# A change to a kernel

A Trainium2 kernel in raw Bass. Each change is traced through the code before it is run; then its result is given, and at the end why.

## The inputs

From the reference program:

~~~python
D_MODEL = 1024
BATCH = 1
SEQ = 512
DEPTH = 1
GRID_W = 64
CTX_LEN = 256
RET_HEADS = 4
RET_W = D_MODEL // 2
RET_HEAD_DIM = RET_W // RET_HEADS
MLSTM_HEADS = 4
MLSTM_W = D_MODEL // 2
MLSTM_HEAD_DIM = MLSTM_W // MLSTM_HEADS
MIX_W = RET_W + MLSTM_W
GATE_COLS = 4 * MLSTM_HEADS
IN_COLS = 4 * RET_W + 4 * MLSTM_W + GATE_COLS
CONV_W = 3
CHUNK = 128
ROPE_BASE = 10000.0
N_EXPERTS = 64
TOP_K = 8
N_GROUPS = 8
TOPK_GROUPS = 4
EXPERT_FF = 256
SHARED_FF = 256
ROUTED_SCALE = 2.5
EXPERT_BLOCK = 128
N_MOD = 6
EPS = 1e-6
kernel_name = 'hybrid_retention_mlstm_moe_dit_block'
_drawn_inputs = setup_inputs
def setup_inputs(seed: int = 0) -> dict:
    key = jax.random.key(seed)
    ks = jax.random.split(key, 24)
    f32 = jnp.float32
    def nrm(k, shape, scale):
        return jax.random.normal(k, shape, f32) * scale
    D = D_MODEL
    decay_base = jnp.asarray(np.log(-np.log(1.0 - 2.0 ** (-5.0 - np.arange(RET_HEADS)))), dtype=f32)
    fb = jnp.linspace(3.0, 6.0, MLSTM_HEADS, dtype=f32)
    zb = jnp.zeros((MLSTM_HEADS,), f32)
    gate_base = jnp.stack([zb, fb, zb, fb])
    return {
        'x': nrm(ks[0], (BATCH, SEQ, D), 1.0),
        'c': nrm(ks[1], (BATCH, D), 1.0),
        'ctx': nrm(ks[2], (BATCH, CTX_LEN, D), 1.0),
        'c_ctx': nrm(ks[3], (D,), 1.0),
        'w_mod': nrm(ks[4], (DEPTH, D, N_MOD * D), D ** -0.5),
        'b_mod': nrm(ks[5], (DEPTH, N_MOD * D), 0.02),
        'norm_g': 1.0 + nrm(ks[6], (DEPTH, 4, D), 0.05),
        'w_in': nrm(ks[7], (DEPTH, D, IN_COLS), D ** -0.5),
        'ret_log_decay': decay_base[None, None, :] + nrm(ks[8], (DEPTH, 2, RET_HEADS), 0.1),
        'ret_norm_g': 1.0 + nrm(ks[9], (DEPTH, RET_W), 0.05),
        'mlstm_conv_w': nrm(ks[10], (DEPTH, CONV_W, 2 * MLSTM_W), CONV_W ** -0.5),
        'mlstm_conv_b': nrm(ks[11], (DEPTH, 2 * MLSTM_W), 0.02),
        'mlstm_gate_b': gate_base[None] + nrm(ks[12], (DEPTH, 4, MLSTM_HEADS), 0.1),
        'mlstm_norm_g': 1.0 + nrm(ks[13], (DEPTH, MLSTM_W), 0.05),
        'w_out': nrm(ks[14], (DEPTH, MIX_W, D), MIX_W ** -0.5),
        'w_router': nrm(ks[15], (DEPTH, D, N_EXPERTS), D ** -0.5),
        'router_bias': nrm(ks[16], (DEPTH, N_EXPERTS), 0.01),
        'w_gate': nrm(ks[17], (DEPTH, N_EXPERTS, D, EXPERT_FF), D ** -0.5),
        'w_up': nrm(ks[18], (DEPTH, N_EXPERTS, D, EXPERT_FF), D ** -0.5),
        'w_down': nrm(ks[19], (DEPTH, N_EXPERTS, EXPERT_FF, D), EXPERT_FF ** -0.5),
        'ws_gate': nrm(ks[20], (DEPTH, D, SHARED_FF), D ** -0.5),
        'ws_up': nrm(ks[21], (DEPTH, D, SHARED_FF), D ** -0.5),
        'ws_down': nrm(ks[22], (DEPTH, SHARED_FF, D), SHARED_FF ** -0.5),
    }
def setup_inputs(seed=0):
    import zlib
    import numpy as np
    out = dict(_drawn_inputs(seed))
    spreads = {}
    factors = {'mlstm_conv_b': 6.794}
    for name, (base, spread) in spreads.items():
        noise = np.random.default_rng([zlib.crc32(name.encode()), seed]).standard_normal(out[name].shape)
        drawn = base * np.exp(spread * noise) if base else spread * noise
        out[name] = jnp.asarray(drawn.astype(out[name].dtype))
    for name, factor in factors.items():
        out[name] = (out[name] * factor).astype(out[name].dtype)
    return out
~~~

## The kernel

This version passes the check below. Parts that the changes do not touch are left out, as marked.

~~~python
from contextlib import ExitStack
import numpy as np
import concourse.bass as bass
from concourse import mybir
F32 = mybir.dt.float32
I32 = mybir.dt.int32
U32 = mybir.dt.uint32
ALU = mybir.AluOpType
ACT = mybir.ActivationFunctionType
AX = mybir.AxisListType
P = 128
D = 1024
KD = D // P
SEQ, CTX = 512, 256
TL, TC = SEQ // P, CTX // P
H = 4
HD = 128
W = H * HD
CHUNKS = TL + TC
# ... lines 20 to 37 left out
for _name, _n in [("ident", P), ("iota", P), ("iota64", P), ("ones", P), ("le", P), ("lt", P), ("relp", P), ("reln", P),
# ... lines 39 to 43 left out
def constants():
# ... lines 45 to 53 left out
    put("ones", 1.0)
# ... lines 55 to 61 left out
    put("p", p)
    put("rp", P - 1 - p)
    put("p1", p + 1)
    put("rp1", P - p)
    put("trash", TRASH + 1 + p)
    put("half", (p >= 64) - 2.0)
    put("slot", p % U * 3)
    put("tok1", p + 1 + P * np.arange(TL)[None, :])
    put("eps", EPS)
    sel = np.zeros((P, H, P), np.float32)
    for h in range(H):
        sel[h, h] = 1.0
    put("sel", sel.reshape(P, -1))
    quarter = HD // 4
    freqs = np.float32(10000.0) ** (-np.arange(quarter, dtype=np.float32) / np.float32(quarter))
    tok = np.arange(SEQ)
    ang = np.concatenate([(tok // GRID_W).astype(np.float32)[:, None] * freqs,
                          (tok % GRID_W).astype(np.float32)[:, None] * freqs], -1).astype(np.float32)
    lay = lambda a: a.reshape(TL, P, 64).transpose(1, 0, 2).reshape(P, -1)
    put("cos", lay(np.cos(ang)))
    put("sin", lay(np.sin(ang)))
    return c
def project_jobs():
    jobs = [("vec", None, 0)]
    jobs += [("mod1", s, s) for s in range(4)]
    jobs += [("modT", None, 0)]
    for k in range(KD):
# ... lines 89 to 113 stand in the diff
NSLOT = 3
NBANK = 6
MOD_TILES = 4
def build(nc, t, out, upto=5):
    ctx = ExitStack()
    with ctx:
        def sb(name, shape, dt=F32):
            return ctx.enter_context(nc.sbuf_tensor(name, shape, dt))
        def sem(name):
            return ctx.enter_context(nc.semaphore(name))
        h_dram = nc.dram_tensor("h_rows", (SEQ, D), F32, kind="Internal").ap()
        y_dram = nc.dram_tensor("y_rows", (SEQ + P, D), F32, kind="Internal").ap()
        m_dram = nc.dram_tensor("mod_rows", (4, D), F32, kind="Internal").ap()
        CT = sb("CT", [P, NCONST])
        X = sb("X", [P, TL, D])
        RING = sb("RING", [P, U * 6144])
        PR = sb("PR", [P, 24600])
        ST = sb("ST", [P, 2056])
        DM = sb("DM", [P, H, P])
        VECT = sb("VECT", [P, 72])
        MODS = sb("MODS", [P, P])
        CC = sb("CC", [P, 2 * (KD - 1) + 32])
        MM = sb("MM", [P, 2, 16])
        MODA = sb("MODA", [P, 2, KD])
        SS = sb("SS", [P, 6])
        RST = sb("RST", [P, 6])
        WG = sb("WG", [P, KD, 16])
        GT = sb("GT", [P, CHUNKS, 16])
        COL = sb("COL", [P, 12, 16])
# ... lines 143 to 154 left out
        def const(name, rows=P):
            a, b = CONST[name]
            return CT[0:rows, a:b]
# ... lines 158 to 163 left out
        ident = const("ident")
        cos = const("cos").rearrange("p (t d) -> p t d", t=TL)
        sin = const("sin").rearrange("p (t d) -> p t d", t=TL)
        sel = const("sel").rearrange("p (h m) -> p h m", h=H)
        BLI = CT[0:1, CONST["sel"][0]:CONST["sel"][0] + 4 * LIST + NE + 2].bitcast(I32)
        slots = [ring(s * 4096, 4096).rearrange("p (k n) -> p k n", k=KD) for s in range(NSLOT)]
        HT = ring(12288, 4096).rearrange("p (k n) -> p k n", k=KD)
        HTC = ring(16384, 2048).rearrange("p (k n) -> p k n", k=KD)
        RK = heads(pr(0, 2048))
        RV = heads(pr(2048, 2048))
        MQT = pr(4096, 2048).rearrange("p (h n) -> p h n", h=H)
        MKT = pr(6144, 2048).rearrange("p (h n) -> p h n", h=H)
        MK = heads(pr(8192, 2048))
        RQT = pr(10240, 2048).rearrange("p (h n) -> p h n", h=H)
        RKT = pr(12288, 2048).rearrange("p (h n) -> p h n", h=H)
        MV = heads(pr(14336, 2064), 129)
        RKC = heads(pr(16400, 1024))
        RVC = heads(pr(17424, 1024))
        MVC = heads(pr(18448, 1032), 129)
        MKC = heads(pr(19480, 1024))
        RG = pr(20504, 2048).rearrange("p (t n) -> p t n", t=TL)
        MO = pr(22552, 2048).rearrange("p (t n) -> p t n", t=TL)
        MKTC = pr(10240, 1024).rearrange("p (h n) -> p h n", h=H)
        XN = pr(12288, 6144).rearrange("p (t n) -> p t n", t=6)
        XC = pr(4096, 2048).rearrange("p (t n) -> p t n", t=TC)
        VEC = MODS[0:72, :]
# ... lines 190 to 195 stand in the diff
        last_of_slab = {s: n for n, (_, s, _) in enumerate(jobs) if s is not None}
        w_mod_v = t["w_mod"][0].rearrange("(k p) n -> p k n", p=P)
        w_in_v = t["w_in"][0].rearrange("(k p) n -> p k n", p=P)
        ld_const, ld_vec, ld_x, ld_xc, ld_wg = (sem(n) for n in ("ld_const", "ld_vec", "ld_x", "ld_xc", "ld_wg"))
        slab_ld = [sem(f"slab_ld{s}") for s in range(NSLOT + 1)]
        def slab(n):
            if n == NSLOT:
                return HT, slab_ld[NSLOT], 16
            slot = n % NSLOT
            return slots[slot], slab_ld[slot], 16 * (n // NSLOT + (slot > 0 or n == 0))
        ps_full = sem("ps_full")
        ps_free = [sem(f"ps_free{b}") for b in range(NBANK)]
        cc_ok, ss_ok, std_ok, xn_ok, moda_ok, silu_ok, rope_own = (sem(n) for n in (
# ... lines 209 to 215 stand in the diff
            ins.then_inc(s, 1)
            eng.wait_ge(s, count[0])
        dve_n, act_n, pool_n = [0], [0], [0]
        def evacuated(eng, n):
            eng.wait_ge(ps_free[n % NBANK], n // NBANK + 1)
        def hT_tile(i, k):
            return HT[:, k, i * P:(i + 1) * P] if i < TL else HTC[:, k, (i - TL) * P:(i - TL + 1) * P]
        def decay_tmp(n):
            return TMP1[:, n % 2, 0:P]
        with nc.Block() as block:
            @block.sync
            def _(sp):
                for name, rows, at_row in (("c", 8, 0), ("c_ctx", 8, 8), ("norm0", 8, 16), ("bmod0", 16, 24),
                                           ("conv_w", 24, 40), ("conv_b", 8, 64)):
                    src = {"c": t["c"][0, :], "c_ctx": t["c_ctx"], "norm0": t["norm_g"][0, 0, :],
                           "bmod0": t["b_mod"][0, 0:2048], "conv_w": t["mlstm_conv_w"][0].rearrange("a n -> (a n)"),
                           "conv_b": t["mlstm_conv_b"][0]}[name]
                    sp.dma_start(VEC[at_row:at_row + rows, :], src.rearrange("(r n) -> r n", n=P)).then_inc(ld_vec, 16)
                sp.dma_start(CT[:, :], t["consts"]).then_inc(ld_const, 16)
                for n in range(SLABS):
                    place, loaded, _ = slab(n)
                    if n > NSLOT:
                        sp.wait_ge(ps_full, last_of_slab[n - NSLOT] + 1)
                    if n in IN_SLABS:
                        src = w_in_v[:, :, IN_SLABS[n]:IN_SLABS[n] + 512]
                    else:
                        m = n if n < 4 else 4 + (n - 5) // 2
                        src = w_mod_v[:, :, m * 512:(m + 1) * 512]
                    sp.dma_start(place, src).then_inc(loaded, 16)
            @block.gpsimd
            def _(pool):
                nc.gpsimd.memset(CC[:, 2 * KD:], 0.0).then_inc(cc_zero, 1)
# ... lines 248 to 251 left out
            def _(act):
# ... lines 253 to 260 left out
                for i in range(TC):
                    nc.scalar.activation(XN[:, TL + i, :], XC[:, i, :], ACT.Square, accum_out=SS[:, TL + i:TL + i + 1]).then_inc(ss_ok, 1)
                evacuated(act, 0)
                nc.scalar.activation(CC[:, 0:2 * KD].rearrange("p (k s) -> p s k", s=2), VECT[:, 0:16].rearrange("p (s k) -> p s k", s=2),
                                     ACT.Silu).then_inc(cc_ok, 1)
                act.wait_ge(ss_ok, 6)
                act.wait_ge(ld_const, 16)
                nc.scalar.activation(RST[:, :], SS[:, :], ACT.Sqrt, bias=const("eps"), scale=1.0 / D).then_inc(std_ok, 1)
# ... lines 269 to 273 left out
                for h in range(H):
                    for d, rel in enumerate(("relp", "reln")):
# ... lines 276 to 278 left out
                        nc.scalar.activation(decay_tmp(n), const(rel), ACT.Exp, scale=LG[:, d * 4 + h:d * 4 + h + 1]).then_inc(em_ok, 1)
                n_silu = 0
                for n, (what, _, i) in enumerate(jobs):
                    bank = n % NBANK
                    full = PS[:, bank, :]
# ... lines 284 to 288 left out
                    if what in ("rq", "xcT") or what == "rk" and i < TL:
                        continue
                    if what in ("mk", "mkc", "mq"):
                        evacuated(act, n)
                        dst = {"mk": MKT[:, i, :], "mkc": MKTC[:, i, :], "mq": MQT[:, i, :]}[what]
                        nc.scalar.activation(dst, ACC[:, n_silu % 2, 0:(CTX if what == "mkc" else SEQ)], ACT.Silu).then_inc(silu_ok, 1)
                        n_silu += 1
                        continue
                    act.wait_ge(ps_full, n + 1)
                    if what == "mod1":
                        ins = nc.scalar.copy(MODROW[:, i], full[:, 0:P])
                    elif what == "xT":
                        ins = nc.scalar.activation(HT[:, i, :], full, ACT.Identity, bias=MM[:, 0, i:i + 1], scale=MODA[:, 0, i:i + 1])
                    elif what == "gate":
                        ins = nc.scalar.copy(GT[:, :, :].rearrange("p c n -> p (c n)"), full[:, 0:96])
                    elif what in ("mv", "rv", "rk"):
                        lat, cx = {"mv": (MV, MVC), "rv": (RV, RVC), "rk": (RK, RKC)}[what]
                        dst = lat[:, i] if i < TL else cx[:, i - TL]
                        ins = nc.scalar.copy(dst[:, :, 0:HD], full.rearrange("p (h d) -> p h d", h=H))
                    elif what == "mkT":
                        dst = MK[:, i] if i < TL else MKC[:, i - TL]
                        ins = nc.scalar.copy(dst, full.rearrange("p (h d) -> p h d", h=H))
                    elif what in ("rkT", "rqT"):
                        dst = (RKT if what == "rkT" else RQT)[:, :, i * P:(i + 1) * P]
                        ins = nc.scalar.copy(dst, full.rearrange("p (h d) -> p h d", h=H))
                    elif what == "rg":
                        ins = nc.scalar.activation(RG[:, i, :], full, ACT.Silu)
# ... lines 316 to 329 stand in the diff
                def o(ins):
                    own(dve, dve_own, dve_n, ins)
                dve.wait_ge(ps_full, 1)
                nc.vector.tensor_copy(VECT[:, :], PS[:, 0, 0:72]).then_inc(ps_free[0], 1)
                evacuated(dve, 0)
                dve.wait_ge(ld_const, 16)
                dve.wait_ge(act_own, 2)
                for a, (f, b) in enumerate((("rp", "p"), ("p1", "rp1"))):
                    nc.vector.tensor_scalar(RARG[:, a, 0:4], LG[:, 0:4], const(f), None, ALU.mult)
                    nc.vector.tensor_scalar(RARG[:, a, 4:8], LG[:, 4:8], const(b), None, ALU.mult)
                nc.vector.tensor_scalar(RARG[:, 2, :], LG[:, :], float(P), None, ALU.mult).then_inc(rarg_ok, 1)
                dve.wait_ge(rdec_ok, 1)
                o(nc.vector.tensor_scalar(RDEC[:, 1, :], RDEC[:, 1, :], SCALE, None, ALU.mult))
                for h in range(H):
                    for d, mask in enumerate(("le", "ge")):
                        n = 2 * h + d
                        dve.wait_ge(em_ok, n + 1)
                        if d == 0:
                            ins = nc.vector.scalar_tensor_tensor(out=DM[:, h, :], in0=decay_tmp(n), scalar=SCALE, in1=const(mask), op0=ALU.mult, op1=ALU.mult)
                        else:
                            o(nc.vector.scalar_tensor_tensor(out=decay_tmp(n), in0=decay_tmp(n), scalar=SCALE, in1=const(mask), op0=ALU.mult, op1=ALU.mult))
                            ins = nc.vector.tensor_tensor(DM[:, h, :], DM[:, h, :], decay_tmp(n), ALU.add)
                        ins.then_inc(em_used, 1)
                        dve.wait_ge(em_used, n + 1)
                dve.wait_ge(std_ok, 1)
                o(nc.vector.reciprocal(RST[:, :], RST[:, :]))
                for i in range(6):
# ... lines 357 to 365 stand in the diff
                        bmod = VECT[:, 24:40].unsqueeze(1).to_broadcast([P, 2, 16])
                        ng0 = VECT[:, 16:24].unsqueeze(1).to_broadcast([P, 2, KD])
                        nc.vector.tensor_tensor(MM[:, :, :], mt, bmod, ALU.add).then_inc(ps_free[bank], 1)
                        evacuated(dve, n)
                        nc.vector.scalar_tensor_tensor(out=MODA[:, :, :], in0=MM[:, :, 8:16], scalar=1.0, in1=ng0,
                                                       op0=ALU.add, op1=ALU.mult).then_inc(moda_ok, 1)
                    elif what == "xcT":
                        if i == 0:
                            dve.wait_ge(moda_ok, 1)
                        dve.wait_ge(ps_full, n + 1)
                        nc.vector.tensor_scalar(HTC[:, i, :], full[:, 0:CTX], MODA[:, 1, i:i + 1], MM[:, 1, i:i + 1],
                                                ALU.mult, ALU.add).then_inc(ps_free[bank], 1)
                    elif what in ("mk", "mkc", "mq"):
                        dve.wait_ge(ps_full, n + 1)
                        N = CTX if what == "mkc" else SEQ
                        f = (0 if what == "mq" else H) + i
                        w = [VECT[:, 40 + 8 * j + f:41 + 8 * j + f] for j in range(3)]
                        acc = ACC[:, n_conv % 2, 0:N]
                        if n_conv >= 2:
                            dve.wait_ge(silu_ok, n_conv - 1)
                        o(nc.vector.tensor_scalar(acc, full[:, 0:N], w[1], VECT[:, 64 + f:65 + f], ALU.mult, ALU.add))
                        o(nc.vector.scalar_tensor_tensor(out=acc[:, 1:N], in0=full[:, 0:N - 1], scalar=w[0], in1=acc[:, 1:N], op0=ALU.mult, op1=ALU.add))
                        nc.vector.scalar_tensor_tensor(out=acc[:, 0:N - 1], in0=full[:, 1:N], scalar=w[2], in1=acc[:, 0:N - 1],
                                                       op0=ALU.mult, op1=ALU.add).then_inc(ps_free[bank], 1)
                        n_conv += 1
                    elif what == "rq" or what == "rk" and i < TL:
                        dve.wait_ge(ps_full, n + 1)
                        ph = full.rearrange("p (h s d) -> p h s d", h=H, s=2)
                        cs, sn = (a[:, i, :].unsqueeze(1).to_broadcast([P, H, 64]) for a in (cos, sin))
                        if what == "rk":
                            dst = RK[:, i]
                        else:
                            if i >= 2:
                                dve.wait_ge(ps_full, at["rqT", i - 2] + 1)
                            dst = RQS[:, i % 2, :].rearrange("p (h d) -> p h d", h=H)
                        a, b = (TMP1[:, j, :].rearrange("p (h s d) -> p h s d", h=H, s=2) for j in range(2))
                        for s in range(2):
                            nc.vector.tensor_tensor(a[:, :, s, :], ph[:, :, s, :], cs, ALU.mult)
                            nc.vector.tensor_tensor(b[:, :, s, :], ph[:, :, 1 - s, :], sn, ALU.mult).then_inc(rope_own, 1)
                        dve.wait_ge(rope_own, 2 * n_rope + 2)
                        nc.vector.tensor_tensor(dst[:, :, 0:64], a[:, :, 0, :], b[:, :, 0, :], ALU.subtract)
                        nc.vector.tensor_tensor(dst[:, :, 64:128], a[:, :, 1, :], b[:, :, 1, :], ALU.add).then_inc(ps_free[bank], 1)
                        n_rope += 1
                        evacuated(dve, n)
            @block.tensor
            def _(pe):
                pe.wait_ge(ld_const, 16)
                pe.wait_ge(ld_vec, 16 * 6)
                for n, (what, s, i) in enumerate(jobs):
                    bank = n % NBANK
                    full = PS[:, bank, :]
                    if n >= NBANK:
                        pe.wait_ge(ps_free[bank], n // NBANK)
                    if s is not None:
                        w, loaded, count = slab(s)
# ... lines 421 to 427 stand in the diff
                            vectors = CC[:, 2 * k:2 * k + 32]
                            for g in range(MOD_TILES):
                                last = nc.tensor.matmul(full[g * 32:(g + 1) * 32, 0:P], vectors, w[:, k, g * P:(g + 1) * P],
                                                        start=k == 0, stop=k == KD - 1)
                    elif what == "modT":
                        for s1 in range(4):
                            evacuated(pe, at["mod1", s1])
                        for s1 in range(4):
                            last = nc.tensor.transpose(full[:, s1 * P:(s1 + 1) * P], MODROW[:, s1], ident)
                    elif what in ("xT", "xcT"):
                        pe.wait_ge(xn_ok, 6)
                        for c in range(TL if what == "xT" else TC):
                            src = XN[:, c if what == "xT" else TL + c, i * P:(i + 1) * P]
                            last = nc.tensor.transpose(full[:, c * P:(c + 1) * P], src, ident)
                    elif what in ("mk", "mkc", "mq"):
                        evacuated(pe, at["xT", KD - 1])
                        evacuated(pe, at["xcT", KD - 1])
                        h = HTC if what == "mkc" else HT
                        N = CTX if what == "mkc" else SEQ
                        for k in range(KD):
                            last = nc.tensor.matmul(full[:, 0:N], w[:, k, i * HD:(i + 1) * HD], h[:, k, :], start=k == 0, stop=k == KD - 1)
                    elif what == "gate":
                        pe.wait_ge(ld_wg, 16)
                        for c in range(TL + TC):
                            for k in range(KD):
                                last = nc.tensor.matmul(full[:, c * 16:(c + 1) * 16], hT_tile(c, k), WG[:, k, :], start=k == 0, stop=k == KD - 1)
                    elif what == "mkT":
                        pe.wait_ge(silu_ok, 2 * H)
                        src = MKT[:, :, i * P:(i + 1) * P] if i < TL else MKTC[:, :, (i - TL) * P:(i - TL + 1) * P]
                        for h in range(H):
                            last = nc.tensor.transpose(full[:, h * HD:(h + 1) * HD], src[:, h, :], ident)
                    elif what in ("rkT", "rqT"):
                        evacuated(pe, at[what[:2], i])
                        src = RK[:, i] if what == "rkT" else RQS[:, i % 2, :].rearrange("p (h d) -> p h d", h=H)
                        for h in range(H):
                            last = nc.tensor.transpose(full[:, h * HD:(h + 1) * HD], src[:, h, :], ident)
                    else:
                        for k in range(KD):
                            last = nc.tensor.matmul(full, hT_tile(i, k), w[:, k, :], start=k == 0, stop=k == KD - 1)
# ... lines 467 to 471 left out
        def chunk_of(n):
            s, d = divmod(n, 2)
            if s < TC:
                return False, (s if d == 0 else TC - 1 - s)
            return True, (s - TC if d == 0 else TL - 1 - (s - TC))
        def pos_of(n):
            lat, c = chunk_of(n)
            return TC + c if lat else c
        KINDS = {
            "all": list(range(UNITS)),
            "lat": [n for n in range(UNITS) if n // 2 >= TC],
            "intra": [n for n in range(UNITS) if TC <= n // 2 < TC + TL // 2],
# ... lines 484 to 519 left out
        ld_gb, gT_full, gT_out, rows_ok, nl_ok, exp_ok, tt_ok, tt_zero = (sem(n) for n in (
            "ld_gb", "gT_full", "gT_out", "rows_ok", "nl_ok", "exp_ok", "tt_ok", "tt_zero"))
        ld_wo, ld_gain, gated = sem("ld_wo"), sem("ld_gain"), sem("gated")
        col_full, col_ok, dpb_full, dpb_ok = (sem(n) for n in ("col_full", "col_ok", "dpb_full", "dpb_ok"))
        r_sc, r_out, r_in, r_st, m_qk, m_a, m_num, m_in, m_st = (sem("pe_" + n) for n in (
            "r_sc", "r_out", "r_in", "r_st", "m_qk", "m_a", "m_num", "m_in", "m_st"))
        pt_ok, or_ok, s_ok, z_ok, pt2_ok, nd_ok, c_ok, om_ok = (sem("dve_" + n) for n in (
            "pt", "or", "s", "z", "pt2", "nd", "c", "om"))
        ro_ok, kd_ok, e_ok, kw_ok, ti_ok = (sem("act_" + n) for n in ("ro", "kd", "e", "kw", "ti"))
        with nc.Block() as block:
            @block.sync
            def _(sp):
# ... lines 532 to 536 left out
                sp.wait_ge(kw_ok, 2 * TC)
                sp.wait_ge(m_st, 2 * TC)
# ... lines 539 to 548 left out
            def _(act):
                for g in range(CHUNKS):
                    pos = TC + g if g < TL else g - TL
                    act.wait_ge(gT_full, g + 1)
                    nc.scalar.copy(GR[:, :, pos * P:(pos + 1) * P],
# ... lines 554 to 556 left out
                nc.scalar.activation(LF, LF, ACT.Ln, bias=const("ones", 4)[:, 0:1]).then_inc(nl_ok, 1)
                act.wait_ge(tt_zero, 1)
                act.wait_ge(rows_ok, 2)
                nc.scalar.copy(TTd[0:4], AR).then_inc(exp_ok, 1)
# ... lines 561 to 568 left out
                for n in range(UNITS):
# ... lines 570 to 577 left out
                    if lat:
                        act.wait_ge(z_ok, upto_unit("lat", n))
                        nc.scalar.activation(ZE, ZE, ACT.Exp, scale=-1.0).then_inc(e_ok, 1)
                        if n in KINDS["intra"]:
                            act.wait_ge(r_out, upto_unit("intra", n))
                            nc.scalar.copy(OR[:, c], PS[:, 1, :].rearrange("p (h n) -> p h n", h=H)).then_inc(ro_ok, 1)
# ... lines 584 to 597 left out
            def _(dve):
                def o(ins):
                    own(dve, dve_own, dve_n, ins)
# ... lines 601 to 603 left out
                for d in range(2):
                    o(nc.vector.tensor_scalar(ZF[:, d], GR[:, 2 * d + 1], GB[:, 2 * d + 1:2 * d + 2], None, ALU.add))
# ... lines 606 to 611 left out
                for n in range(UNITS):
                    last = nc.vector.tensor_tensor_scan(row(BB, n % 2, pos_of(n)), const("ones", 4), row(LF, n % 2, pos_of(n)), 0.0,
                                                        op0=ALU.mult, op1=ALU.add)
                o(last)
                for d in range(2):
                    last = nc.vector.scalar_tensor_tensor(out=AR[:, d], in0=GR[:, 2 * d], scalar=GB[:, 2 * d:2 * d + 1], in1=BB[:, d],
                                                          op0=ALU.add, op1=ALU.subtract)
                last.then_inc(rows_ok, 1)
                dve.wait_ge(rows_ok, 2)
                for s in range(STEPS):
# ... lines 622 to 626 left out
                    for d in range(2):
                        n = 2 * s + d
                        end = pos_of(n) * P + (P - 1 if d == 0 else 0)
                        nc.vector.tensor_tensor(MST[:, d, s + 1:s + 2], BB[:, d, end:end + 1], AA[:, d, end:end + 1], ALU.add)
                        ins = nc.vector.tensor_tensor(DPE[:, n:n + 1], MST[:, d, s:s + 1], AA[:, d, end:end + 1], ALU.subtract)
                    o(ins)
                nc.vector.tensor_tensor(W3, BB, AA, ALU.add).then_inc(rows_ok, 1)
# ... lines 634 to 643 left out
                for b in range(3):
                    dve.wait_ge(col_full, b + 1)
                    src = PS[:, b, :].rearrange("p (n q m) -> p n q m", n=4, q=4)[:, :, :, 0:4]
                    dst = COL[:, 4 * b:4 * b + 4, :].rearrange("p n (q m) -> p n q m", q=4)
                    o(nc.vector.tensor_copy(dst, src))
# ... lines 649 to 653 left out
                def masks(n):
                    neg = const("negf" if n % 2 == 0 else "negb")
# ... lines 656 to 665 left out
                for n in range(UNITS):
                    lat, c = chunk_of(n)
                    s, d = divmod(n, 2)
                    if lat:
# ... lines 670 to 672 left out
                        for h in range(H):
                            ins = nc.vector.scalar_tensor_tensor(out=OR[:, c, h], in0=PS[:, 2, h * P:(h + 1) * P],
                                                                 scalar=RDEC[:, 1, 4 * d + h:4 * d + h + 1], in1=OR[:, c, h],
                                                                 op0=ALU.mult, op1=ALU.add)
                        ins.then_inc(or_ok, 1)
                    if n in KINDS["state"]:
# ... lines 679 to 684 left out
                        else:
                            for h in range(H):
                                ins = nc.vector.scalar_tensor_tensor(out=SR[:, d, h], in0=SR[:, d, h], scalar=RDEC[:, 2, 4 * d + h:4 * d + h + 1],
                                                                     in1=kv[:, h], op0=ALU.mult, op1=ALU.add)
                        ins.then_inc(s_ok, 1)
                        wait(dve, s_ok, upto_unit("state", n))
                    if lat:
# ... lines 692 to 698 left out
                        nc.vector.tensor_tensor(ND.rearrange("p (a n) -> p a n", a=2), PS[:, 6:8, 0:258], TI, ALU.add).then_inc(nd_ok, 1)
# ... lines 700 to 704 left out
                        for h in range(H):
                            if n in KINDS["intra"]:
                                ins = nc.vector.tensor_scalar(OM[:, c, h], ND4[:, h, 0:HD], DEN[:, 4 + h:5 + h], None, ALU.mult)
                            else:
                                ins = nc.vector.scalar_tensor_tensor(out=OM[:, c, h], in0=ND4[:, h, 0:HD], scalar=DEN[:, 4 + h:5 + h],
                                                                     in1=OM[:, c, h], op0=ALU.mult, op1=ALU.add)
# ... lines 711 to 714 left out
                    if n in KINDS["state"]:
# ... lines 716 to 721 left out
                        else:
                            for h in range(H):
                                ins = nc.vector.scalar_tensor_tensor(out=SM[:, d, h], in0=SM[:, d, h], scalar=DPB[:, h, n:n + 1],
                                                                     in1=kv[:, h // 2, h % 2], op0=ALU.mult, op1=ALU.add)
# ... lines 726 to 855 left out
        BLF = pr(19456, 6 * LIST, 1).rearrange("p (a n) -> p a n", a=6)
        ld_wr, ld_sh, ld_bc, ld_fold, ld_rb = (sem("ld_" + n) for n in ("wr", "sh", "bc", "fold", "rb"))
        bn_ok, sd_ok, yn_ok, yT_full, yT_out, z_full, z_out, sq_ok, x1_ok, sq2_ok, hp_ok, h_st, h_st2, hT_full, hT_out = (sem("c_" + n) for n in (
            "bn", "sd", "yn", "yTf", "yTo", "zf", "zo", "sq", "x1", "sq2", "hp", "hst", "hst2", "hTf", "hTo"))
        r_out, sc_in, r_full, sc_ok, sg_full, su_full, ss_silu, hid_ok, sT_full, sT_out, sd_full, sd_out, y_st, zero_ok = (sem("c_" + n) for n in (
            "ro", "scin", "rf", "sc", "sgf", "suf", "silu", "hid", "sTf", "sTo", "sdf", "sdo", "yst", "zero"))
        y_st2 = sem("c_yst2")
        sc_done = sem("sc_done")
        msk_ok, rank_full, cnt_full, cmp_in, cmp_ok, list_full, pend_full, bl_ok = (sem("c_" + n) for n in (
# ... lines 865 to 869 left out
        w_ld = [[sem(f"{name}_ld{u}") for u in range(U)] for name, *_ in weights]
        def load(eng, m, e, u):
            dst, src = ring(u * 6144 + weights[m][1], 2048), w_src[m][bass.ds(e, 1)]
            if m < 2:
                src = src.rearrange("e p n -> (e p) n")
            else:
                dst, src = dst.rearrange("p (k n) -> p k n", k=2), src.rearrange("e p k n -> (e p) k n")
            eng.dma_start(dst, src).then_inc(w_ld[m][u], 16)
        def z_banks(i):
            return PS[:, 2 + 2 * (i % 2):4 + 2 * (i % 2), :]
        def router_tile(dve, o, i):
            sc3 = SEL.rearrange("p (g e) -> p g e", g=NG)
            o(nc.vector.tensor_tensor(SEL, SC[:, i], RB, ALU.add))
# ... lines 883 to 886 left out
            o(nc.vector.tensor_tensor(GRP[:, 0:8], m8[:, :, 0], m8[:, :, 1], ALU.add))
# ... lines 888 to 896 left out
            o(nc.vector.tensor_tensor(sm, sm, gn, ALU.add))
# ... lines 898 to 905 left out
        with nc.Block() as block:
            @block.sync
            def _(sp):
                sp.dma_start(WO[:, 6:KD], w_out_v[:, 6:KD]).then_inc(ld_wo, 16)
                for m in range(4):
                    sp.dma_start(BC[:, m], m_dram[m].partition_broadcast(P)).then_inc(ld_bc, 16)
                for dst, src in zip(FOLD, [t["b_mod"][0, (2 + m) * D:(3 + m) * D] for m in range(4)] + [t["norm_g"][0, m] for m in (1, 2, 3)]):
                    sp.dma_start(dst, src.partition_broadcast(P)).then_inc(ld_fold, 16)
# ... lines 914 to 943 left out
            def _(act):
                def norm_std(i, dst, src_ss):
                    return nc.scalar.activation(dst, src_ss, ACT.Sqrt, bias=const("eps"), scale=1.0 / D)
                def head_std(i):
                    act.wait_ge(bn_ok, i + 1)
                    nc.scalar.activation(MVR[:, :, 1], MVR[:, :, 1], ACT.Sqrt, bias=const("eps")).then_inc(sd_ok, 1)
                def y_transposed(i):
# ... lines 951 to 953 left out
                    nc.scalar.copy(YT[i % 2].rearrange("p (b k) n -> p b (k n)", b=2), PS[:, 0:2, :]).then_inc(yT_out, 1)
# ... lines 955 to 962 left out
                def h_transposed(i):
                    act.wait_ge(hT_full, i + 1)
                    nc.scalar.copy(HT2[:, :, i * P:(i + 1) * P], PS[:, 6:8, :].rearrange("p b (k n) -> p (b k) n", n=P)).then_inc(hT_out, 1)
                    act.wait_ge(r_full, i + 1)
                    nc.scalar.copy(SC[:, i], PS[:, 6, 0:NE]).then_inc(r_out, 1)
# ... lines 968 to 981 left out
                for i in range(TL):
# ... lines 983 to 987 left out
                    nc.scalar.copy(SHT[:, i % 2], PS[:, 4, 0:FF].rearrange("p (c n) -> p c n", c=2)).then_inc(sT_out, 1)
# ... lines 989 to 991 left out
                    nc.scalar.copy(SHY[:, i % 2, 0:512], PS[:, 2, :]).then_inc(sd_out, 1)
                    nc.scalar.copy(SHY[:, i % 2, 512:1024], PS[:, 3, :]).then_inc(sd_out, 1)
# ... lines 994 to 996 left out
            def _(dve):
                def o(ins):
                    own(dve, dve_own, dve_n, ins)
# ... lines 1000 to 1020 left out
                def residual(i):
# ... lines 1022 to 1025 left out
                    nc.vector.tensor_tensor(X[:, i], X[:, i], TB, ALU.add).then_inc(x1_ok, 1)
# ... lines 1027 to 1032 left out
                    nc.vector.tensor_tensor(HP[:, i % 2].rearrange("q (k p) -> q p k", k=KD), TB.rearrange("q (p k) -> q p k", k=KD),
                                            BC[:, 1].rearrange("q (p k) -> q p k", k=KD), ALU.add).then_inc(hp_ok, 1)
# ... lines 1035 to 1039 left out
                for m in range(4):
                    last = nc.vector.tensor_tensor(BC[:, m], BC[:, m], FOLD[m], ALU.add)
                o(last)
                nc.vector.tensor_tensor(BC[:, 0], BC[:, 0], FOLD[4], ALU.mult)
                nc.vector.scalar_tensor_tensor(out=BC[:, 2], in0=BC[:, 2], scalar=1.0, in1=FOLD[5], op0=ALU.add, op1=ALU.mult)
# ... lines 1045 to 1073 left out
                o(nc.vector.scalar_tensor_tensor(out=rk1, in0=rank, scalar=1.0, in1=MSK, op0=ALU.add, op1=ALU.mult))
# ... lines 1075 to 1082 left out
                for l in range(1, LEVELS):
                    nc.vector.scalar_tensor_tensor(out=CNT[0:NE, 0:1], in0=cnt, scalar=float(l * P), in1=CNT[0:NE, 0:1],
                                                   op0=ALU.is_gt, op1=ALU.add).then_inc(cmp_in, 1)
# ... lines 1086 to 1089 left out
                o(nc.vector.tensor_scalar(CMP[0:NE, :], const("iota", NE)[:, 0:LIST], PEND[0:NE], None, ALU.is_ge))
                o(nc.vector.tensor_tensor(PEND[0:NE], PEND[0:NE], CNT[0:NE, 0:1], ALU.subtract))
                nc.vector.scalar_tensor_tensor(out=CMP2[0:NE, :], in0=const("iota", NE)[:, 0:LIST], scalar=PEND[0:NE], in1=CMP[0:NE, :],
# ... lines 1093 to 1098 left out
                code, expert, small, kind, level, full = (BLF[:, m, :] for m in range(6))
                o(nc.vector.tensor_tensor(level, const("iota", 1)[:, 0:LIST], st_j, ALU.subtract))
                o(nc.vector.tensor_scalar(level, level, float(LEVELS - 1), None, ALU.min))
                nc.vector.scalar_tensor_tensor(out=code, in0=level, scalar=float(CODES), in1=e_j, op0=ALU.mult, op1=ALU.add)
                nc.vector.tensor_scalar(expert, e_j, float(NE - 1), None, ALU.min)
                o(nc.vector.scalar_tensor_tensor(out=full, in0=level, scalar=float(-P), in1=n_j, op0=ALU.mult, op1=ALU.add))
                o(nc.vector.tensor_scalar(small, full, float(SMALL), None, ALU.is_le))
                o(nc.vector.scalar_tensor_tensor(out=kind, in0=small, scalar=float(KINDS_FULL), in1=slot_j, op0=ALU.mult, op1=ALU.add))
                o(nc.vector.tensor_copy(BLI[:, 0:4 * LIST], BLF[:, 0:4, :].rearrange("p a n -> p (a n)")))
                nc.vector.tensor_scalar(BLI[:, 4 * LIST:4 * LIST + NE + 1], JST[0:1, 4 * LIST + 1:], 1.0, None, ALU.add)
                o(nc.vector.tensor_scalar(full[:, 0:ITERS], const("iota", 1)[:, 0:ITERS], float(U), total, ALU.mult, ALU.is_lt))
                o(nc.vector.reduce_sum(full[:, ITERS:ITERS + 1], full[:, 0:ITERS], AX.X))
                nc.vector.tensor_copy(BLI[:, 4 * LIST + NE + 1:], full[:, ITERS:ITERS + 1]).then_inc(bl_ok, 1)
                dve.wait_ge(bl_ok, 1)
                for u in range(U):
                    nc.vector.tensor_copy(RHS[:, u, :, 2], const("tok1"))
            @block.tensor
            def _(pe):
# ... lines 1117 to 1197 left out
                for i in range(TL):
                    out_i = PS[:, 6, 256 + i * NE:256 + (i + 1) * NE]
                    for j in range(i + 1):
                        last = nc.tensor.matmul(out_i, const("lt" if j == i else "ones"), MSK[:, j], start=j == 0, stop=j == i)
                last.then_inc(rank_full, 1)
                for i in range(TL):
                    last = nc.tensor.matmul(PS[0:NE, 7, 0:1], MSK[:, i], const("ones")[:, 0:1], start=i == 0, stop=i == TL - 1)
# ... lines 1205 to 1207 left out
                nc.tensor.matmul(PS[0:NE, 7, 1:2], const("le", NE)[:, 0:NE], CNT[0:NE, 0:1], start=True, stop=True).then_inc(pend_full, 1)
# ... lines 1209 to 1211 left out
                nc.tensor.matmul(PS[0:1, 7, 2:2 + LIST], const("ones", NE)[:, 0:1], CMP[0:NE, :], start=True, stop=True)
                nc.tensor.matmul(PS[0:1, 7, 2 + LIST:2 + 2 * LIST], CNT[0:NE, 0:1], CMP[0:NE, :], start=True, stop=True)
                nc.tensor.matmul(PS[0:1, 7, 2 + 2 * LIST:2 + 3 * LIST], NTOK[0:NE, 0:1], CMP2[0:NE, :], start=True, stop=True)
                nc.tensor.matmul(PS[0:1, 7, 2 + 3 * LIST:2 + 4 * LIST], const("slot", NE), CMP2[0:NE, :], start=True, stop=True)
                nc.tensor.matmul(PS[0:1, 7, 2 + 4 * LIST:3 + 4 * LIST], CNT[0:NE, 0:1], const("ones", NE)[:, 0:1], start=True, stop=True)
                nc.tensor.matmul(PS[0:1, 7, 3 + 4 * LIST:4 + 4 * LIST + NE], CNT[0:NE, 0:1], const("lt", NE)[:, 0:NE + 1], start=True, stop=True).then_inc(list_full, 1)
# ... lines 1218 to 1234 left out
        x_ld = [sem(f"x_ld{u}") for u in range(U)]
        gu_full = sem("e_guf")
        gu_arrived, down_arrived = sem("gu_arrived"), sem("down_arrived")
        rhs_ok, oh_ok, idx_full, eq_ok, idx_ok, xT_full, xT_out = (sem("e_" + n) for n in (
            "rhs", "oh", "idxf", "eq", "idx", "xTf", "xTo"))
        silu2_ok, hid2_ok, h2T_full, h2T_out, y_full, y_act, y_dve = (sem("e_" + n) for n in (
            "silu", "hid", "hTf", "hTo", "yf", "yact", "ydve"))
        sidx_ok, cleared = sem("e_sidx"), sem("cleared")
        gather_go, scatter_go = sem("gather_go"), sem("scatter_go")
        def rounds(eng):
            return eng.snap(eng.value_load(BLI[0:1, 4 * LIST + NE + 1:4 * LIST + NE + 2], min_val=1, max_val=ITERS))
        with nc.Block() as block:
            @block.sync
            def _(sp):
                def gu_complete(u, count):
                    for m in range(2):
                        sp.wait_ge(w_ld[m][u], count)
                    sp.sem_inc(gu_arrived, 1)
                def down_complete(u, count):
                    sp.wait_ge(w_ld[2][u], count)
# ... lines 1255 to 1257 left out
                def step(e, u, count):
# ... lines 1259 to 1264 left out
                    gu_complete((u - 1) % U, count)
                    down_complete((u - 2) % U, count if u != 1 else count + (-16))
# ... lines 1267 to 1279 left out
            def _(pool):
# ... lines 1281 to 1299 left out
                with pool.Fori(0, ITERS) as i:
                    with pool.If(i < n_rounds):
                        for u in range(U):
# ... lines 1303 to 1310 left out
                            with pool.If(small > 0):
                                nc.gpsimd.indirect_dma_start(
                                    out=y_half, out_offset=bass.IndirectOffsetOnAxis(ap=IDX[:, u, 2:3], axis=0),
                                    in_=YB[:, u, 0:512], in_offset=None, compute_op=ALU.add).then_inc(sc_done, 16)
                            with pool.Else():
                                nc.gpsimd.indirect_dma_start(
                                    out=y_dram, out_offset=bass.IndirectOffsetOnAxis(ap=IDX[:, u, 1:2], axis=0),
                                    in_=YB[:, u], in_offset=None, compute_op=ALU.add).then_inc(sc_done, 16)
# ... lines 1319 to 1323 left out
            def _(act):
# ... lines 1325 to 1327 left out
                def xT_evacuate(u, v):
                    act.wait_ge(xT_full, v)
                    for half in range(2):
                        ins = nc.scalar.copy(XBT[:, u, half * 4:half * 4 + 4, :], PS[:, 2 + half, :].rearrange("p (k n) -> p k n", k=4))
# ... lines 1332 to 1339 left out
                with act.Fori(0, ITERS) as i:
                    with act.If(i < n_rounds):
                        for u in range(U):
# ... lines 1343 to 1346 left out
                            nc.scalar.copy(YB[:, u, 0:512], PS[:, 6, :]).then_inc(y_act, 1)
            @block.vector
            def _(dve):
# ... lines 1350 to 1363 left out
                def scatter_index(u, v):
                    dve.wait_ge(idx_ok, v)
                    nc.vector.tensor_scalar(EQ[:, u:u + 1], TOK[:, u], 0.0, const("trash"), ALU.is_equal, ALU.mult).then_inc(eq_ok, 1)
                    dve.wait_ge(eq_ok, v + v + (-1))
                    nc.vector.tensor_scalar(EQ2[:, u:u + 1], EQ[:, u:u + 1], 2.0, const("half"), ALU.mult, ALU.add).then_inc(eq_ok, 1)
                    nc.vector.tensor_scalar(IDX[:, u, 1:2], TOK[:, u], 1.0, EQ[:, u:u + 1], ALU.subtract, ALU.add)
                    dve.wait_ge(eq_ok, v + v)
                    nc.vector.tensor_scalar(IDX[:, u, 2:3], TOK[:, u], 2.0, EQ2[:, u:u + 1], ALU.mult, ALU.add).then_inc(sidx_ok, 1)
# ... lines 1372 to 1388 left out
                with dve.Fori(0, ITERS) as i:
                    with dve.If(i < n_rounds):
                        for u in range(U):
                            ahead = (u + 1) % U
                            one_hot(i * U + (u + 4), ahead, i * U + (u + 5))
                            dve.wait_ge(h2T_full, i * U + (u + 1))
                            nc.vector.tensor_copy(HBT[:, u], PS[:, 4, 0:FF]).then_inc(h2T_out, 1)
                            hidden(ahead, i * U + (u + 2))
                            dve.wait_ge(sc_done, i * (16 * U) + 16 * (u + 1))
                            scatter_index(ahead, i * U + (u + 2))
                            dve.wait_ge(y_full, i * U + (u + 2))
                            nc.vector.tensor_copy(YB[:, u, 512:1024], PS[:, 7, :]).then_inc(y_dve, 1)
                            indices(ahead, i * U + (u + 5))
# ... lines 1402 to 1506 left out
        yl_ld = [sem(f"yl_ld{i}") for i in range(TL)]
        fin_sq, fin_sd, fin_ok, out_st = (sem(n) for n in ("fin_sq", "fin_sd", "fin_ok", "out_st"))
        with nc.Block() as block:
# ... lines 1510 to 1518 left out
            def _(act):
                for i in range(TL):
# ... lines 1521 to 1525 left out
                    nc.scalar.activation(RF[:, i, 1:2], RF[:, i, 0:1], ACT.Sqrt, bias=const("eps"), scale=1.0 / D).then_inc(fin_sd, 1)
            @block.vector
            def _(dve):
                for i in range(TL):
# ... lines 1530 to 1533 left out
                    nc.vector.tensor_tensor(X[:, i], X[:, i], TB2[:, i % 2], ALU.add).then_inc(fin_ok, 1)
# ... lines 1535 to 1552 left out
~~~

## The check

Each version is built for the chip and then run in the instruction-level simulator with its race detector on. The run must end, and the outputs must be finite and agree with the reference within bounds. A version can fail by a data race, a semaphore race, a deadlock, NaN or inf, wrong values, a read of memory that it has not written, or a refusal by the build. The simulator fills memory that was never written with NaN and refuses most reads of bytes that still belong to an earlier tile.

## Change 1, to the kernel above

~~~diff
--- before.py
+++ after.py
@@ -89,25 +89,18 @@
         jobs += [("xT", None, k), ("xcT", None, k)]
     jobs += [("mk", 4, h) for h in range(H)] + [("mkc", 4, h) for h in range(H)]
     jobs += [("gate", None, 0)]
-    jobs += [("mod2", 5, 0)]
-    jobs += [("mv", 6, t) for t in range(TL + TC)]
+    jobs += [("mv", 6, t) for t in range(TL)] + [("mod2", 5, 0)] + [("mv", 6, t) for t in range(TL, TL + TC)]
     jobs += [("mkT", None, t) for t in range(TL + TC)]
-    jobs += [("mod2", 7, 1)]
-    jobs += [("rk", 8, t) for t in range(TL + TC)]
-    jobs += [("mod2", 9, 2)]
-    jobs += [("rv", 10, t) for t in range(TL + TC)]
+    jobs += [("rk", 8, t) for t in range(TL)] + [("mod2", 7, 1)] + [("rk", 8, t) for t in range(TL, TL + TC)]
+    jobs += [("rv", 10, t) for t in range(TL)] + [("mod2", 9, 2)] + [("rv", 10, t) for t in range(TL, TL + TC)]
     jobs += [("rkT", None, t) for t in range(TL)]
-    jobs += [("mod2", 11, 3)]
-    jobs += [("mq", 12, h) for h in range(H)]
+    jobs += [("mq", 12, h) for h in range(3)] + [("mod2", 11, 3), ("mq", 12, 3)]
     jobs += [("mod2", 13, 4)]
     jobs += [("rq", 14, t) for t in range(2)]
     jobs += [("rqT", None, 0), ("rq", 14, 2), ("rqT", None, 1), ("rq", 14, 3)]
-    jobs += [("mod2", 15, 5)]
-    jobs += [("rg", 16, t) for t in range(TL)]
+    jobs += [("rg", 16, t) for t in range(3)] + [("mod2", 15, 5), ("rg", 16, 3)]
     jobs += [("rqT", None, 2), ("rqT", None, 3)]
-    jobs += [("mod2", 17, 6)]
-    jobs += [("mo", 18, t) for t in range(TL)]
-    jobs += [("mod2", 19, 7)]
+    jobs += [("mo", 18, 0), ("mod2", 17, 6), ("mo", 18, 1), ("mo", 18, 2), ("mod2", 19, 7), ("mo", 18, 3)]
     return jobs
 IN_SLABS = {4: 5 * W, 6: 6 * W, 8: W, 10: 2 * W, 12: 4 * W, 14: 0, 16: 3 * W, 18: 7 * W}
 SLABS = 20
@@ -190,6 +183,8 @@
         MODROW = ST[:, 0:512].rearrange("p (s n) -> p s n", s=4)
         ACC = ST[:, 0:1024].rearrange("p (b n) -> p b n", b=2)
         RQS = ST[:, 1024:2048].rearrange("p (b n) -> p b n", b=2)
+        def mod_sum(i):
+            return RQS[:, 0, :] if i < 5 else ACC[:, 0, :]
         TMP1 = pr(22552, 1024).rearrange("p (b n) -> p b n", b=2)
         jobs = project_jobs()
         at = {(what, i): n for n, (what, _, i) in enumerate(jobs)}
@@ -209,7 +204,7 @@
             "cc_ok", "ss_ok", "std_ok", "xn_ok", "moda_ok", "silu_ok", "rope_own"))
         ld_small, rarg_ok, rdec_ok, em_ok, em_used = (sem(n) for n in (
             "ld_small", "rarg_ok", "rdec_ok", "em_ok", "em_used"))
-        ms_st, cc_zero = sem("ms_st"), sem("cc_zero")
+        ms_st, cc_zero, m2_ok = sem("ms_st"), sem("cc_zero"), sem("m2_ok")
         dve_own, act_own, pool_own = (sem(n) for n in ("dve_own", "act_own", "pool_own"))
         def own(eng, s, count, ins):
             count[0] += 1
@@ -316,14 +311,11 @@
                     elif what == "mo":
                         ins = nc.scalar.activation(MO[:, i, :], full, ACT.Sigmoid)
                     elif what == "mod2":
-                        if i:
-                            act.wait_ge(ms_st, 16 * i)
-                        ins = nc.scalar.copy(MODS[:, :], full[:, 0:P])
+                        ins = nc.scalar.copy(mod_sum(i)[0:1, :], full[0:1, :])
                     ins.then_inc(ps_free[bank], 1)
                     if what == "mod2":
                         evacuated(act, n)
-                        dst = m_dram[i // 2, (i % 2) * 512:(i % 2 + 1) * 512].rearrange("(g n) -> g n", n=P)
-                        act.dma_start(dst, MODS[0:P:32, :]).then_inc(ms_st, 16)
+                        act.dma_start(m_dram[i // 2:i // 2 + 1, (i % 2) * 512:(i % 2 + 1) * 512], mod_sum(i)[0:1, :]).then_inc(ms_st, 16)
                 act.wait_ge(ms_st, 16 * 8)
             @block.vector
             def _(dve):
@@ -357,9 +349,28 @@
                     src = X[:, i, :] if i < TL else XC[:, i - TL, :]
                     nc.vector.tensor_scalar(XN[:, i, :], src, RST[:, i:i + 1], None, ALU.mult).then_inc(xn_ok, 1)
                 n_conv = n_rope = 0
+                def multiply(s, i):
+                    w, loaded, count = slab(s)
+                    dve.wait_ge(loaded, count)
+                    if i:
+                        dve.wait_ge(ms_st, 16 * i)
+                    if i == 5:
+                        dve.wait_ge(silu_ok, 3 * H)
+                    acc = mod_sum(i)
+                    o(nc.vector.tensor_scalar(acc, w[:, 0, :], CC[:, 0:1], None, ALU.mult))
+                    for k in range(1, KD):
+                        last = nc.vector.scalar_tensor_tensor(out=acc, in0=w[:, k, :], scalar=CC[:, 2 * k:2 * k + 1], in1=acc, op0=ALU.mult, op1=ALU.add)
+                        if k < KD - 1:
+                            o(last)
+                    last.then_inc(m2_ok, 1)
                 for n, (what, _, i) in enumerate(jobs):
                     bank = n % NBANK
                     full = PS[:, bank, :]
+                    ahead = n + 3
+                    if ahead < len(jobs) and jobs[ahead][0] == "mod2":
+                        multiply(jobs[ahead][1], jobs[ahead][2])
+                    if what == "rq" and i == 0:
+                        dve.wait_ge(ms_st, 16 * 5)
                     if what == "modT":
                         dve.wait_ge(ps_full, n + 1)
                         mt = full.rearrange("p (c r) -> p r c", r=32)[:, 0:2, :]
@@ -421,7 +432,10 @@
                         pe.wait_ge(loaded, count)
                     if what == "vec":
                         last = nc.tensor.transpose(full[:, 0:72], VEC, const("ident", 72)[:, 0:72])
-                    elif what in ("mod1", "mod2"):
+                    elif what == "mod2":
+                        pe.wait_ge(m2_ok, i + 1)
+                        last = nc.tensor.matmul(full[0:1, :], const("ones")[:, 0:1], mod_sum(i), start=True, stop=True)
+                    elif what == "mod1":
                         pe.wait_ge(cc_ok, 1)
                         pe.wait_ge(cc_zero, 1)
                         for k in range(KD):
~~~

### Trace

1. Hunks in order.
   - `project_jobs`: moves the `mod2` jobs, all but `mod2(4)`, inside other runs, so slabs 5, 7 and 9 are used after slabs 6, 8, 10 have started.
   - `mod_sum(i)`: returns `RQS[:, 0, :]` (ST columns 1024:1536) for i below 5, and `ACC[:, 0, :]` (ST columns 0:512) otherwise.
   - New semaphore `m2_ok`.
   - ACT `mod2`: copies one row of 512 from PSUM into row 0 of `mod_sum(i)`, then sends a DMA to `m_dram` that increments `ms_st`. The ACT-side wait on `ms_st` per job is dropped.
   - DVE: new `multiply(s, i)`, called three jobs ahead, plus a wait on `ms_st` before the first `rq`.
   - PE `mod2`: one matmul of the ones column against `mod_sum(i)`.

2. Job numbers with KD = 8, TL = 4, TC = 2, H = 4.
   - vec 0, mod1 1–4, modT 5, xT/xcT 6–21, mk 22–25, mkc 26–29, gate 30.
   - mv0–3 31–34, mod2(0) 35, mv4–5 36–37, mkT 38–43.
   - rk0–3 44–47, mod2(1) 48, rk4–5 49–50.
   - rv0–3 51–54, mod2(2) 55, rv4–5 56–57, rkT 58–61.
   - mq0–2 62–64, mod2(3) 65, mq3 66, mod2(4) 67.
   - rq0–1 68–69, rqT0 70, rq2 71, rqT1 72, rq3 73.
   - rg0–2 74–76, mod2(5) 77, rg3 78, rqT2–3 79–80.
   - mo0 81, mod2(6) 82, mo1–2 83–84, mod2(7) 85, mo3 86.

3. Does the reordering break slab reuse? SP waits `ps_full, last_of_slab[n - NSLOT] + 1`. Slab 8 replaces slab 5 in slot 2 and waits for `ps_full` 36, which is job 35. That matmul waits for `m2_ok` 1, raised by the last DVE instruction that reads slab 5. Slab 9 waits for 38 (mv5), slab 10 for 49, slab 11 for 51, slab 12 for 56, slab 13 for 58. The DVE reads finish before the replacement starts. The load count for slab 5 is 16*(1+1) = 32 on `slab_ld[2]`, after slabs 2 and 5, so that agrees too.

4. Is `CC` written before DVE reads it? ACT writes `CC[:, 0:2 * KD]` with column 2k + s and raises `cc_ok`. DVE has no direct wait on it, but PE waits `cc_ok` in `mod1`, and DVE waits for `ps_full` at `modT` (6) before job 32's multiply. The order is transitive. Column 2k with s = 0 is the vector from `c`, the one wanted, and the pool memset covers columns 16 onward only.

5. Are the new operands legal? The `tensor_scalar` and `scalar_tensor_tensor` calls read SBUF with [P, 1] scalars, all starting at partition 0. The accumulation chain goes through `o(...)`, which waits each time; the last step raises `m2_ok`. The PE operand is a [128, 1] stationary and a [128, 512] moving operand into one row of 512 fp32, exactly one 2 KiB bank, within the limit that the Trainium skill's PSUM page gives. `full[0:1, :]` is at partition 0. The DMA has a [1, 512] source and destination. No refusal is visible.

6. First trip, i = 0: DVE iteration 32 calls `multiply(5, 0)`, with no `ms_st` wait. Slab 5 needs only `ps_full` for slab 2's job. RQS has no earlier use in the printed lines. PE 35 follows, ACT copies into row 0 after `ps_full`, then the DMA starts after `evacuated(act, n)`. This trip runs.

7. Trips i = 1 and 2: called at iterations 45 and 52, waiting for `ms_st` 16 and 32. Those need ACT to finish jobs 35 and 48. At iteration 45 DVE has done rk0 (44); ACT's jobs up to 35 need only DVE work up to job 29. At iteration 52, ACT jobs up to 48 include mkT 38–43, which need `silu_ok` from much earlier. Neither waits on DVE work still to come.

8. Trip i = 3: called at iteration 62, before DVE processes mq0, waiting for `ms_st` 48. That is mod2(2), job 55 on ACT. ACT jobs 50–55 (rk, rv, mod2) need PE only. PE needs freed banks, all from ACT or DVE jobs before 56. The wait clears, and DVE does the mq0 and mq1 convolutions at 62 and 63.

9. Trip i = 4: `ahead = n + 3` equals 67 at n = 64, so `multiply(13, 4)` runs before DVE handles job 64 (mq2). It executes `dve.wait_ge(ms_st, 16 * i)`, which is 64. Can 64 be reached? Each mod2 DMA gives 16, so the fourth, mod2(3) at job 65, is required. That DMA is issued by ACT in `act.dma_start(m_dram[...], ...)`, after ACT handles job 64.

10. What does ACT do at job 64? For `mq` it executes `evacuated(act, n)`, which is `ps_free[64 % 6 = 4] >= 64 // 6 + 1 = 11`. Bank 4 holds jobs 4, 10, 16, …, 64: eleven jobs, one increment each. The eleventh is the DVE convolution of job 64, `.then_inc(ps_free[bank], 1)`, which stands after the `multiply` call in the same DVE iteration.

11. So DVE is blocked on `ms_st` 64 until ACT passes job 64, and ACT is blocked at job 64 until DVE passes its `multiply`. Could the ACT DMA be issued out of order? No: the DMA comes later in ACT's own instruction stream, behind a wait in that stream. Could another engine raise `ms_st`? The printed lines have only this DMA incrementing it. PE can finish jobs 64 and 65, since `m2_ok` 4 was raised at iteration 62, but that does not evacuate job 64. The cycle depends on no timing.

12. The remaining trips, briefly. At iteration 68, `ms_st` 80 needs ACT job 67, behind mq3 at 66, which DVE would already have done. For i = 5 at iteration 74, `silu_ok` 12 and `ms_st` 80 likewise refer to past work. Trips i = 6 at 79 and i = 7 at 82 wait for jobs 77 and 82, which need no pending DVE work on ACT's side. Only i = 4 closes a loop, because mod2(3) and mod2(4) are two jobs apart with an `mq` three before the second.

13. Weighing: slab reuse, the `CC` order and operand legality close on the printed lines. The cycle at iteration 64 holds on every schedule and stands before any output is produced. The forecast is that the run stops with DVE waiting on `ms_st` and ACT waiting on `ps_free[4]`: a deadlock.

Verdict before the run: it deadlocks (chance of passing: 3 in 100).

### Result

The version deadlocked.

~~~text
DeadlockException: Deadlock detected!
simulate(): machine quiescent with 19 timeline(s) still parked — deadlock:
  core 0 I-1353: parked on SemWait { wait: SyncWait { sync_type: semaphore, id: 130, ant_name: Some("m2_ok"), wait_mode: sem_ge_imm, wait_value: Some(5), wait_reg: None }, receive_overhead_ns: 29 }
  core 0 I-1524: parked on SemWait { wait: SyncWait { sync_type: semaphore, id: 96, ant_name: Some("barrier_Pool_Activation_PE_DVE_SP_gather"), wait_mode: sem_ge_imm, wait_value: Some(4), wait_reg: None }, receive_overhead_ns: 8 }
  core 0 I-249: parked on SemWait { wait: SyncWait { sync_type: semaphore, id: 114, ant_name: Some("ps_free4"), wait_mode: sem_ge_imm, wait_value: Some(11), wait_reg: None }, receive_overhead_ns: 8 }
  core 0 I-547: parked on SemWait { wait: SyncWait { sync_type: semaphore, id: 128, ant_name: Some("ms_st"), wait_mode: sem_ge_imm, wait_value: Some(64), wait_reg: None }, receive_overhead_ns: 7 }
[cut]
~~~

## Trying a fix

Steps 9 to 11 found this fault. I-547 is the `ms_st` 64 wait, I-249 the `ps_free4` 11 wait, and I-1353, at `m2_ok` 5, is PE behind them; the printed message is cut. `multiply(13, 4)` must follow the `mq2` convolution, which a lead of two jobs supplies.

~~~diff
--- before.py
+++ after.py
@@ -367,5 +367,5 @@
                     bank = n % NBANK
                     full = PS[:, bank, :]
-                    ahead = n + 3
+                    ahead = n + 2
                     if ahead < len(jobs) and jobs[ahead][0] == "mod2":
                         multiply(jobs[ahead][1], jobs[ahead][2])
~~~

The fifth sum moves to iteration 65, after job 64 is convolved, so ACT can pass jobs 64 and 65 and raise `ms_st` to 64. The other sums move to iterations 33, 46, 53, 63, 75, 80 and 83; each waits only for earlier jobs and released slabs. Buffer sharing and counts stay unchanged. The remaining risk is a race or wrong value hidden behind the deadlock, or an effect of a left-out line; neither shows in the printed code. Chance of passing: 88 in 100.

The patched version passed the check.

The run confirms that a lead of two jobs breaks the cycle and that all eight sums get through; it was not run on a chip. This cures the fault and gives up one job of lead for every sum. At iteration 65, `ms_st` 64 comes from job 65 itself, where DVE has no work.

## Why change 1 failed

The rule comes from the code: a wait must not stand in an engine's stream ahead of an increment that the awaited work itself needs. Before the change DVE had no part in `mod2`. ACT waited for `ms_st` itself, and only on DMAs that stood earlier in its own stream. A chip would hang too; the Trainium skill's hang page names unsatisfiable semaphore waits as a cause.

The trace in hindsight. Steps 9 to 11 decided it, and their numbers recount correctly. The first run confirms that the multiplies of trips i = 0 to 3 get through, as steps 6 to 8 concluded. Step 7's "need only DVE work up to job 29" is false: PE's job 35 waits for `m2_ok` 1, which DVE raises at iteration 32. Step 8 likewise leaves out that job 55 needs `m2_ok` 3, raised at iteration 52. Both sums lie earlier in DVE's stream than the waits in question, so the conclusions stand. Step 12's trips i = 5 to 7 ran only in the patched version, one iteration later than the step places them. Step 4's ordering of `CC` through `ps_full` rests partly on the left-out `ps_full` increment; the patched version passed with no direct wait on `cc_ok` in DVE, which agrees with that step.

To carry over. When work is issued several jobs ahead on one engine, check for each trip that the increment it waits for does not depend, directly or through other engines' waits, on work that stands later in the first engine's own stream. After changing a lead or moving a job, recheck every wait that counted on its completion.
